# A change to a kernel

A Trainium2 kernel in raw Bass. Each change is traced through the code before it is run; then its result is given, and at the end why.

## The inputs

From the reference program:

~~~python
D_MODEL = 1024
BATCH = 1
SEQ = 256
DEPTH = 2
GRID_W = 64
CTX_LEN = 256
NORM_EPS = 1e-6
RW_HEAD_DIM = 64
RW_DIM = D_MODEL // 2
RW_HEADS = RW_DIM // RW_HEAD_DIM
RW_LORA_W = 32
RW_LORA_A = 32
RW_LORA_G = 96
RW_GN_EPS = 64e-5
RW_COLS = 3 * RW_DIM + 2 * RW_LORA_W + 2 * RW_LORA_A + RW_LORA_G
RW_SPLITS = (RW_DIM, 2 * RW_DIM, 3 * RW_DIM, 3 * RW_DIM + 2 * RW_LORA_W, 3 * RW_DIM + 2 * RW_LORA_W + 2 * RW_LORA_A)
MB_HEAD_DIM = 64
MB_DIM = D_MODEL // 2
MB_HEADS = MB_DIM // MB_HEAD_DIM
MB_GROUPS = 2
MB_STATE = 128
MB_CONV = 5
MB_CHUNK = 128
MB_XBC = MB_DIM + 2 * MB_GROUPS * MB_STATE
MB_COLS = MB_DIM + MB_XBC + 2 * MB_HEADS
MB_SPLITS = (MB_DIM, MB_DIM + MB_XBC)
MIX_IN = RW_COLS + MB_COLS
MIX_OUT = RW_DIM + MB_DIM
NA_HEAD_DIM = 64
NA_HEADS = D_MODEL // NA_HEAD_DIM
NA_KH = 8
NA_KW = 16
NA_QB = 16
NA_KB = 32
D_FF = 2816
N_EXPERTS = 8
TOP_K = 2
CONV_WIDTH = 3
D_CONV = 512
N_DIFF_HEADS = 4
DIFF_QK_DIM = 64
DIFF_V_DIM = 128
N_FOURIER_GROUPS = 8
def setup_inputs(seed=0):
    out = dict(first_inputs(seed))
    for name, value in second_inputs(seed + 1).items():
        if name != "x":
            out[name + "_2"] = value
    return out
def setup_inputs(seed=0):
    import zlib
    import numpy as np
    out = dict(_drawn_inputs(seed))
    spreads = {}
    factors = {'rw_w_up': 5.039,
     'rw_k_k': 2.896,
     'rw_k_a': 2.956,
     'rw_gn_w': 5.097,
     'rw_gn_b': 19.76,
     'mb_conv_b': 4.258,
     'mb_d': 4.603,
     'mb_norm_w': 2.811,
     'na_rpb': 27.257,
     'moe_router_b': 17.977,
     'ctx_2': 3.707,
     'ada_b_2': 5.807,
     'lambda_qk_2': 8.0,
     'subln_g_2': 8.0}
    for name, (base, spread) in spreads.items():
        noise = np.random.default_rng([zlib.crc32(name.encode()), seed]).standard_normal(out[name].shape)
        drawn = base * np.exp(spread * noise) if base else spread * noise
        out[name] = jnp.asarray(drawn.astype(out[name].dtype))
    for name, factor in factors.items():
        out[name] = (out[name] * factor).astype(out[name].dtype)
    return out
~~~

## The kernel

This version passes the check below. Parts that the changes do not touch are left out, as marked.

~~~python
import math
from contextlib import ExitStack
import numpy as np
import concourse.bass as bass
from concourse import mybir
F32 = mybir.dt.float32
ALU = mybir.AluOpType
ACT = mybir.ActivationFunctionType
AX = mybir.AxisListType
P = 128
D = 1024
KT = D // P
# ... lines 13 to 16 left out
CTX, LAT = slice(0, TC), slice(TC, T)
# ... lines 18 to 20 left out
HD = 64
# ... lines 22 to 63 left out
def constants():
# ... lines 65 to 71 left out
    c["head"] = i // HD == t // HD
# ... lines 73 to 152 left out
    def did(self, engine, *names):
        self.count[engine] = self.count.get(engine, 0) + 1
        for name in names:
            assert (engine, name) not in self.values, (engine, name)
            self.values[engine, name] = self.count[engine]
        return 1
    def at(self, engine, name):
        return 1 if self.known is None else self.known[engine, name]
# ... lines 161 to 167 left out
def build(nc, w, out, counts, stop="end"):
    did, at, now = counts.did, counts.at, counts.now
    PE, AC, VE = "tensor", "scalar", "vector"
    PEM, ACM, VEM = "tensor, experts", "scalar, experts", "vector, experts"
    slots, first = plan_slots(w)
    with ExitStack() as ctx:
# ... lines 174 to 178 left out
        def cut(t, start, *dims):
            n = int(np.prod(dims))
            ap = t[:, start:start + n]
            if len(dims) == 2:
                ap = ap.rearrange("p (a b) -> p a b", a=dims[0])
            if len(dims) == 3:
                ap = ap.rearrange("p (a b c) -> p a b c", a=dims[0], b=dims[1])
            if len(dims) == 4:
                ap = ap.rearrange("p (a b c d) -> p a b c d", a=dims[0], b=dims[1], c=dims[2])
            return ap
# ... lines 189 to 198 left out
        bank = [ctx.enter_context(nc.psum_tensor(f"bank{b}", [P, 512], F32))[:, :] for b in range(8)]
# ... lines 200 to 212 left out
        pe_done, act_done, vec_done = sem("pe_done"), sem("act_done"), sem("vec_done")
# ... lines 214 to 219 left out
        UNITS = [(d, step if d == 0 else step ^ 1, pg)
# ... lines 221 to 270 left out
        ar = [take(m, 2, 256) for m in ("arena", "h")]
        bh, kh = take("arena", 2, P), take("arena", 2, P)
        sin_ = [take(m, 2, P) for m in ("arena", "h")]
        bkt = [take(m, 4, P) for m in ("arena", "h")]
        bb = [take(m, 4, 256) for m in ("k", "h")]
# ... lines 276 to 280 left out
        xs, us = take("mix", 2, P), take("mix", 2, P)
# ... lines 282 to 442 left out
        def _(pe):
# ... lines 444 to 463 left out
            def product(name, s0, n_slots, rhs, sl, banks, before, of=None, then=None):
                n = sl.stop - sl.start
                j = 0
                for s in range(s0, s0 + n_slots):
                    ws = full(s)
                    for t in range(2):
                        b = banks[j % len(banks)]
                        if j >= len(banks):
                            before(j - len(banks))
# ... lines 473 to 484 left out
            def ada_tiles(k, ws, first_k, last_k):
                for t in range(4):
                    i = mm(bank[7][32 * t:32 * t + 2, :], csil[:, 0, k, :], ws[:, 512 * t:512 * t + 512],
                           start=first_k, stop=last_k, skip_group_check=True)
                return i
            def ada_turned(r):
                pe.wait_ge(act_done, at(AC, ("ada rows", r)))
                pick = ident[0:98, :].rearrange("p (t c) -> p t c", c=32)[:, :, 0:2]
                for q in range(4):
                    i = mm(bank[6][:, 8 * q:8 * q + 8], ada_rows[:, q * P:q * P + P], pick,
                           start=True, stop=True, skip_group_check=True)
# ... lines 496 to 505 left out
            squares_in(0, slice(0, T))
# ... lines 507 to 513 left out
            for half in range(2):
                s = first["zg"] + half
                ws = full(s)
                for c in range(NCH):
                    for k in range(KT):
                        if half == 0 and c == 0:
                            normed(0, k)
                        i = mm(bank[2 + c][:, half * 256:half * 256 + 256], aT[:, k, c * P:c * P + P],
                               ws[:, k, :], start=(k == 0), stop=(k == KT - 1),
                               skip_group_check=True)
# ... lines 524 to 526 left out
            for c in range(NCH):
                for k in range(KT):
                    i = mm(bank[6][:, 16 * c:16 * c + 16], aT[:, k, c * P:c * P + P], ws[:, k, :],
                           start=(k == 0), stop=(k == KT - 1), skip_group_check=True)
            i.then_inc(pe_done, did(PE, "dt", ("slot", s)))
            product("xbc", first["xbc"], 4, aT, slice(0, T), [0, 1],
# ... lines 533 to 539 left out
            for c in range(NCH):
                cs_ = slice(c * P, c * P + P)
# ... lines 542 to 545 left out
            for g in range(2):
                for c in range(NCH):
                    cs_ = slice(c * P, c * P + P)
                    i = mm(bank[g][:, c * P:c * P + P], xb[:, 4 + g, cs_], xb[:, 6 + g, cs_],
                           start=True, stop=True, skip_group_check=True)
            i.then_inc(pe_done, did(PE, "gram"))
            pe.wait_ge(vec_done, at(VE, "a_tok"))
            for c in range(NCH):
                for d in range(2):
                    i = mm(bank[6][:, 16 * c + 8 * d:16 * c + 8 * d + 8],
                           const("upper_in" if d == 0 else "lower_in"), a_tok[:, c, d, :],
                           start=True, stop=True, skip_group_check=True)
            i.then_inc(pe_done, did(PE, "cs"))
            u = 0
            for d in range(2):
                for step in range(NCH):
                    c = step if d == 0 else step ^ 1
                    cs_ = slice(c * P, c * P + P)
# ... lines 564 to 568 left out
                    for h in range(8):
                        i = mm(bank[h // 4][:, (h % 4) * P:(h % 4) * P + P],
                               a_tok[:, c, d, h:h + 1].broadcast_to([P, P]),
                               const("upper_in" if d == 0 else "lower_in"),
                               start=True, stop=True, skip_group_check=True)
# ... lines 574 to 577 left out
                    if step:
                        for g in range(2):
                            i = mm(bank[3][:, 256 * g:256 * g + 256], xb[:, 6 + g, cs_],
                                   st_m[:, 256 * g:256 * g + 256], start=True, stop=True,
                                   skip_group_check=True)
                        i.then_inc(pe_done, did(PE, ("y off", u)))
                    pe.wait_ge(vec_done, at(VE, ("mt", u)))
                    for h in range(8):
                        i = mm(bank[2][:, h * HD:h * HD + HD], mt[:, h, :],
                               xdt[:, c, h * HD:h * HD + HD], start=True, stop=True,
                               skip_group_check=True)
                    i.then_inc(pe_done, did(PE, ("y diag", u)))
                    pe.wait_ge(vec_done, at(VE, ("xd2", u)))
                    for g in range(2):
                        i = mm(bank[4][:, 256 * g:256 * g + 256], bt[:, c, g * P:g * P + P],
                               xd2[:, 256 * g:256 * g + 256], start=True, stop=True,
                               skip_group_check=True)
# ... lines 595 to 601 left out
            product("rkv", first["rkv"], 6, aT, slice(0, T), [0, 1],
# ... lines 603 to 631 left out
                    if n >= 2:
                        pe.wait_ge(act_done, at(AC, ("ic", (n - 2) // 4, (n - 2) % 4)))
                    else:
                        pe.wait_ge(vec_done, at(VE, ("w0", 0, 1)))
                    mm(bank[b], upw[64 + 32 * d:96 + 32 * d, j * P:j * P + P],
                       llw[64 + 32 * d:96 + 32 * d, :], start=True, stop=True
                       ).then_inc(pe_done, did(PE, ("ic", d, j)))
                    n += 1
            for j in range(4):
                if j >= 2:
                    pe.wait_ge(act_done, at(AC, ("gate", j - 2)))
                else:
                    pe.wait_ge(vec_done, at(VE, ("w0", 1, 2 + j)))
                mm(bank[j % 2], gup[0:96, j * P:j * P + P], llg[0:96, :], start=True, stop=True
                   ).then_inc(pe_done, did(PE, ("gate", j)))
            for j in range(4):
                pe.wait_ge(vec_done, at(VE, ("kk sq", j)))
                if j == 0:
                    pe.wait_ge(act_done, at(AC, ("vt", 3)))
                mm(bank[4 + j], const("head"), kdka[:, j, :], start=True, stop=True
                   ).then_inc(pe_done, did(PE, ("kk", j)))
            for j in range(4):
                pe.wait_ge(vec_done, at(VE, ("rk", j)))
                if j == 0:
                    pe.wait_ge(vec_done, at(VE, ("kk", 3)))
                mm(bank[4 + j], const("head"), kdka[:, j, :], start=True, stop=True
                   ).then_inc(pe_done, did(PE, ("rk", j)))
            def decays(u):
                d, c, pg = UNITS[u]
                if u >= 2:
                    pe.wait_ge(vec_done, at(VE, ("state", u - 2)))
                elif u == 0:
                    pe.wait_ge(vec_done, at(VE, "bonus"))
                    pe.wait_ge(act_done, at(AC, ("gate", 3)))
                    pe.wait_ge(act_done, at(AC, ("sig", 1, 3)))
                for jj in range(2):
                    j = 2 * pg + jj
                    mm(bank[jj][:, 0:258], sig[d][:, c, j * P:j * P + P],
                       const("decay_f" if d == 0 else "decay_b", 258), start=True, stop=True
                       ).then_inc(pe_done, did(PE, ("decays", u, jj)))
            def by_token(u):
                pe.wait_ge(vec_done, at(VE, ("kh", u)))
                for m in range(4):
# ... lines 675 to 697 stand in the diff
                           start=True, stop=True, skip_group_check=True)
                i.then_inc(pe_done, did(PE, (name, u)))
            def squares(u):
                pe.wait_ge(vec_done, at(VE, ("D0", u)))
                four("E2", u, 7, D_[0], E_[0])
# ... lines 703 to 712 stand in the diff
                if not last:
                    decays(u + 1)
                pe.wait_ge(act_done, at(AC, ("E2", u)))
                pe.wait_ge(vec_done, at(VE, ("TT1", u)))
                four("T2", u, 3, E_[1], T_[0])
                four("TT2", u, 4, T_[0], E_[1])
                pe.wait_ge(act_done, at(AC, ("D2", u)))
                four("E4", u, 7, D_[1], E_[1])
                four("D4", u, 2, E_[1], D_[1])
                if not last:
                    by_token(u + 1)
                pe.wait_ge(act_done, at(AC, ("E4", u)))
                pe.wait_ge(vec_done, at(VE, ("TT2", u)))
                four("T4", u, 3, E_[0], T_[1])
# ... lines 727 to 748 stand in the diff
                        for jj in range(2):
                            mm(bank[0][:, P * jj:P * jj + P], ar[u % 2][:, jj, 0:P],
                               sin_[u % 2][:, jj, :], start=True, stop=False,
                               skip_group_check=True)
                            for q in range(2):
                                h = 4 * pg + 2 * jj + q
                                i = mm(bank[0][:, P * jj + HD * q:P * jj + HD * q + HD],
                                       kb[u % 2][:, 2 * q + jj, 0:P],
                                       vt[:, c, h * HD:h * HD + HD],
                                       start=False, stop=True, skip_group_check=True)
                        i.then_inc(pe_done, did(PE, ("x", u)))
                    pe.wait_ge(act_done, at(AC, ("Z", u, lv)))
                    if lv < 2:
                        four(("Tm", lv), u, 3, zt, T_[cur])
                    four(("TTm", lv), u, 4, T_[cur], zt)
                    cur = 1 - cur
                if not last:
                    pe.wait_ge(vec_done, at(VE, ("kb", u + 1, 1)))
                for jj in range(2):
                    mm(bank[5][:, P * jj:P * jj + P], ar[u % 2][:, jj, P:2 * P],
                       sin_[u % 2][:, jj, :], start=(jj == 0), stop=False, skip_group_check=True)
                    for q in range(2):
                        h = 4 * pg + 2 * jj + q
                        mm(bank[5][:, P * jj + HD * q:P * jj + HD * q + HD],
                           kb[u % 2][:, 2 * q + jj, P:2 * P], vt[:, c, h * HD:h * HD + HD],
                           start=False, stop=False, skip_group_check=True)
                pe.wait_ge(act_done, at(AC, ("xs", u)))
                pe.wait_ge(vec_done, at(VE, ("TTm", u, 2)))
                for jj in range(2):
                    for q in range(2):
                        i = mm(bank[1][:, P * jj + HD * q:P * jj + HD * q + HD],
                               TT_[cur][:, 2 * q + jj, :], xs[:, jj, HD * q:HD * q + HD],
                               start=True, stop=True, skip_group_check=True)
                i.then_inc(pe_done, did(PE, ("u", u)))
                if not last:
                    squares(u + 1)
                pe.wait_ge(act_done, at(AC, ("us", u)))
                for jj in range(2):
                    j = 2 * pg + jj
                    mm(bank[6][:, P * jj:P * jj + P], bkt[u % 2][:, jj, :], us[:, jj, :],
                       start=True, stop=False, skip_group_check=True)
                    i = mm(bank[6][:, P * jj:P * jj + P], bkt[u % 2][:, 2 + jj, :],
                           vt[:, c, j * P:j * P + P], start=False, stop=True,
                           skip_group_check=True)
                i.then_inc(pe_done, did(PE, ("s", u)))
                for jj in range(2):
                    for q in range(2):
                        i = mm(bank[5][:, P * jj + HD * q:P * jj + HD * q + HD],
                               bb[u % 2][:, 2 * q + jj, P:2 * P], us[:, jj, HD * q:HD * q + HD],
                               start=False, stop=True, skip_group_check=True)
                i.then_inc(pe_done, did(PE, ("y", u)))
            pe.wait_ge(vec_done, at(VE, "yr norm"))
            for j in range(4):
                turned(("yr turned", j), lambda m: yt[:, m, j * P:j * P + P], 1 + j)
            pe.wait_ge(vec_done, at(VE, "o_rw"))
            product("mix out", first["mix_out"], 4, mix, slice(0, T), [6, 7],
                    lambda j: pe.wait_ge(vec_done, at(VE, ("mix res", j))),
                    then=lambda j: square_in(1, slice(0, T), j))
            def sum_up(g):
                if g >= 2:
                    pe.wait_ge(vec_done, at(VE, ("later", g - 2)))
                for n in (n for n, group in enumerate(GROUP_OF) if group == g):
                    pe.wait_ge(vec_done, at(VE, ("chunk", 2 * n + 1)))
                    o = 4 * (n - GROUP_OF.index(g))
                    for t in range(2):
                        for s in range(2):
                            i = mm(bank[(6 if g < FT - 1 else 0) + g % 2][:, o + 2 * t + s:o + 2 * t + s + 1],
                                   sums[n % SUMS][:, s, t * P:t * P + P], const("ones", 1),
                                   start=True, stop=True, skip_group_check=True)
                i.then_inc(pe_done, did(PE, ("summed", g)))
            for j in range(FT):
                for i_, kind in enumerate(("ffn1", "ffn3")):
                    s = first[kind, j // 2]
                    ws = full(s)
                    if j >= 2 and i_ == 0:
                        pe.wait_ge(vec_done, at(VE, ("gu", j - 2)))
                    t = j % 2
# ... lines 826 to 834 left out
            for n in range(KT):
# ... lines 836 to 845 left out
                if n:
                    square_in(2, slice(0, T), n - 1)
            sum_up(FT + KT - 1)
            square_in(2, slice(0, T), KT - 1)
# ... lines 850 to 854 left out
            product("k1", first["qkv"] + 4, 4, aT, slice(0, T), [1, 2],
# ... lines 856 to 870 left out
            def scores(u):
                j, qt = NA_UNITS[u]
                for q in range(2):
                    hp = slice(64 * q, 64 * q + 64)
                    if u >= 2:
                        pe.wait_ge(act_done, at(AC, ("exp1", u - 2, q)))
                    i = mm(bank[2 * (u % 2) + q], q1[hp, j, qt * P:qt * P + P], k1[hp, j, :],
# ... lines 878 to 885 left out
            def values(u):
# ... lines 887 to 889 left out
                for q in range(2):
                    pe.wait_ge(act_done, at(AC, ("pt1", u, q)))
                    hd, o = 2 * j + q, 128 * (u % 2) + 64 * q
                    for m in range(NCH):
                        i = mm(bank[6][:, o:o + HD], pt[u % 2][q][:, m, :], v1[:, m, hd * HD:hd * HD + HD],
                               start=(m == 0), stop=(m == NCH - 1), skip_group_check=True)
# ... lines 896 to 924 left out
            product("na out", first["na_out"], 4, o1, slice(0, TL), [4, 5],
# ... lines 926 to 928 left out
            for c in range(2):
                for k in range(KT):
                    if c == 0:
                        normed(3, k)
                    i = mm(bank[1][:, 8 * c:8 * c + 8], aT[:, k, TC + c * P:TC + c * P + P],
                           ws[:, k, :], start=(k == 0), stop=(k == KT - 1), skip_group_check=True)
# ... lines 935 to 942 left out
            mm(bank[6][:, 0:8], const("upper"), chosen[:, 0, :], start=True, stop=True,
               skip_group_check=True)
            mm(bank[6][:, 8:16], const("upper"), chosen[:, 1, :], start=True, stop=False,
               skip_group_check=True)
            mm(bank[6][:, 8:16], const("ones"), chosen[:, 0, :], start=False, stop=True,
               skip_group_check=True)
            for c in range(2):
                i = mm(bank[6][:, 16:24], const("ones"), chosen[:, c, :], start=(c == 0),
                       stop=(c == 1), skip_group_check=True)
# ... lines 952 to 960 left out
            with pe.Fori(0, blocks) as e:
                pe.wait_ge(ve_moe, e * vper + at(VEM, "P"))
                pe.wait_ge(pe_moe, e * per + now(PEM))
                for f in range(KT):
                    for c in range(2):
                        i = mm(bank[6 + f // 4][:, (f % 4) * P:(f % 4) * P + P],
                               atok[:, c, f * P:f * P + P], pm[:, c, :], start=(c == 0), stop=(c == 1),
                               skip_group_check=True)
# ... lines 969 to 988 left out
                for q in range(4):
                    for half in range(2):
# ... lines 991 to 993 left out
                        for k in range(FT // 2):
                            i = mm(bank[4 + q // 2][:, 256 * (q % 2):256 * (q % 2) + 256],
                                   Gm[:, 11 * half + k, :], ws[:, k, :], start=(half + k == 0),
                                   stop=(half * k == 10), skip_group_check=True)
                        i.then_inc(pe_moe, did(PEM, ("slot", i0), *([("y", q)] if half else [])))
                for f in range(KT):
                    if f % 4 == 0:
                        pe.wait_ge(ac_moe, e * aper + at(ACM, ("y", f // 4)))
                    i = mm(bank[f // 2][:, 256 * (f % 2):256 * (f % 2) + 256], yp[:, f * P:f * P + P],
                           pgt, start=True, stop=True, skip_group_check=True)
# ... lines 1004 to 1050 left out
            def scores2(w_):
                hd, qt = DIFF_UNITS[w_]
                for cp in range(2):
                    hp = slice(64 * cp, 64 * cp + 64)
                    if w_ >= 2:
                        pe.wait_ge(act_done, at(AC, ("exp2", w_ - 2, cp)))
                    i = mm(bank[2 * (w_ % 2) + cp], q2[hp, hd, qt * P:qt * P + P], k2[hp, hd, :],
# ... lines 1058 to 1064 left out
            def values2(w_):
# ... lines 1066 to 1070 left out
                for m in range(NCH):
                    i = mm(bank[6 + w_ % 2][:, o:o + P], pt2[:, w_ % 2, m, :], v2[:, m, hd * P:hd * P + P],
                           start=(m == 0), stop=(m == NCH - 1), skip_group_check=True)
# ... lines 1074 to 1121 left out
            for c in range(2):
                for g in range(0, KT, 2):
                    if n >= 2:
                        pe.wait_ge(act_done, at(AC, ("fab", n - 2)))
                    for m in range(2):
                        if c == 0:
                            normed(9, g + m)
                        i = mm(bank[2 + n % 2][:, 256 * m:256 * m + 256],
                               aT[:, g + m, TC + c * P:TC + c * P + P], const("cs128", 256),
                               start=True, stop=True, skip_group_check=True)
# ... lines 1132 to 1147 left out
        def _(ac):
# ... lines 1149 to 1190 left out
            def copy(name, dst, src, scale=1.0):
                act(dst, src, ACT.Copy, scale=scale).then_inc(act_done, did(AC, name))
            def ada_rows_out(r):
                copy(("ada rows", r), ada_rows, bank[7][0:98, :])
# ... lines 1195 to 1199 left out
            for k in range(KT):
                square(0, slice(0, T), k)
            norm(0, slice(0, T))
# ... lines 1203 to 1206 left out
            for j in range(8):
                ac.wait_ge(pe_done, at(PE, ("xbc", j)))
                copy(("xbc", j), xpad[:, j, :, 2:TC + 2],
# ... lines 1210 to 1239 left out
            for j in range(14):
# ... lines 1241 to 1244 left out
                copy(("rkv", j), zpad[j % 4][0:m, :, 1:TC + 1],
                     bank[j % 2][0:m, :].rearrange("p (s t) -> p s t", s=2))
            for c in range(NCH):
                ac.wait_ge(pe_done, at(PE, ("vt", c)))
                copy(("vt", c), vt[:, c, :], bank[4 + c])
# ... lines 1250 to 1252 left out
            act(llg[0:96, :], llg[0:96, :], ACT.Sigmoid).then_inc(act_done, did(AC, "lg"))
            for d in range(2):
                for c in range(NCH):
                    ac.wait_ge(vec_done, at(VE, ("w0", d, c)))
                    act(sig[d][:, c, :], sig[d][:, c, :], ACT.Sigmoid
                        ).then_inc(act_done, did(AC, ("sig", d, c)))
            for d in range(2):
                for j in range(4):
                    ac.wait_ge(pe_done, at(PE, ("ic", d, j)))
                    act(ic[d][:, j, :], bank[2 + j % 2], ACT.Sigmoid, bias=col("rw_a0", 4 * d + j)
                        ).then_inc(act_done, did(AC, ("ic", d, j)))
            for j in range(4):
                ac.wait_ge(pe_done, at(PE, ("gate", j)))
                copy(("gate", j), gate[:, j, :], bank[j % 2])
            for j in range(4):
                ac.wait_ge(vec_done, at(VE, ("kk var", j)))
                act(tmpB, tmpA, ACT.Sqrt).then_inc(act_done, did(AC, ("kk root", j)))
            def decays(u):
                for jj in range(2):
                    ac.wait_ge(pe_done, at(PE, ("decays", u, jj)))
                    act(ex[u % 2][:, jj, :], bank[jj][:, 0:258], ACT.Exp
                        ).then_inc(act_done, did(AC, ("ex", u, jj)))
                    act(ei[:, jj, :], bank[jj][:, 0:P], ACT.Exp, scale=-1.0
                        ).then_inc(act_done, did(AC, ("ei", u, jj)))
            def out_of(name, u, b, dst):
                ac.wait_ge(pe_done, at(PE, (name, u)))
                copy((name, u), dst, cut(bank[b], 0, 4, P))
            decays(0)
            out_of("bkt", 0, 5, bkt[0])
            out_of("E2", 0, 7, E_[1])
            out_of("D2", 0, 2, D_[1])
            for u in range(len(UNITS)):
                last = u + 1 == len(UNITS)
                if not last:
                    decays(u + 1)
                out_of("E4", u, 7, E_[0])
                out_of("D4", u, 2, D_[0])
                if not last:
                    out_of("bkt", u + 1, 5, bkt[(u + 1) % 2])
                out_of("E8", u, 7, E_[1])
                for lv in range(3):
                    ac.wait_ge(pe_done, at(PE, (("Z", lv), u)))
                    copy(("Z", u, lv), zt, cut(bank[7], 0, 4, P))
                ac.wait_ge(pe_done, at(PE, ("x", u)))
                copy(("xs", u), xs, cut(bank[0], 0, 2, P))
                ac.wait_ge(pe_done, at(PE, ("u", u)))
                copy(("us", u), us, cut(bank[1], 0, 2, P))
                if not last:
                    out_of("E2", u + 1, 7, E_[1])
                    out_of("D2", u + 1, 2, D_[1])
            ac.wait_ge(vec_done, at(VE, "yr var"))
            act(small[:, 96:128], small[:, 64:96], ACT.Sqrt).then_inc(act_done, did(AC, "yr root"))
            for j in range(4):
                ac.wait_ge(pe_done, at(PE, ("yr turned", j)))
                act(mix[:, j, :], bank[1 + j], ACT.Identity, scale=col("rw_gn_w", j),
                    bias=col("rw_gn_b", j)).then_inc(act_done, did(AC, ("gn", j)))
            squares_after(1, slice(0, T), "mix res")
            norm(1, slice(0, T))
            for j in range(FT):
                ac.wait_ge(pe_done, at(PE, ("ffn1", "tile", j)))
                if j >= 2:
                    ac.wait_ge(vec_done, at(VE, ("gu", j - 2)))
                act(sg[j % 2], bank[2 * (j % 2)], ACT.Silu).then_inc(act_done, did(AC, ("sg", j)))
            squares_after(2, slice(0, T), "ffn res")
            norm(2, slice(0, T))
            for j in range(KT):
                ac.wait_ge(pe_done, at(PE, ("q1", j)))
                copy(("q1", j), q1[:, j, :], bank[1 + j % 2][:, 0:TL], HD ** -0.5)
            for j in range(KT):
                ac.wait_ge(pe_done, at(PE, ("k1", j)))
                copy(("k1", j), k1[:, j, :], bank[1 + j % 2])
            for n in range(16):
                ac.wait_ge(pe_done, at(PE, ("v1", n)))
                copy(("v1", n), v1[:, n % 4, 256 * (n // 4):256 * (n // 4) + 256],
                     bank[3 + n % 2][:, 0:256])
            def weights(u):
                for q in range(2):
                    ac.wait_ge(vec_done, at(VE, ("m1", u, q)))
                    act(pr[u % 2][q], bank[2 * (u % 2) + q], ACT.Exp, bias=negmax[:, u, q:q + 1],
                        accum_out=esum[:, u, q:q + 1]).then_inc(act_done, did(AC, ("exp1", u, q)))
            weights(0)
            for u in range(len(NA_UNITS)):
                if u + 1 < len(NA_UNITS):
                    weights(u + 1)
                for q in range(2):
                    ac.wait_ge(pe_done, at(PE, ("pt1", u, q)))
                    copy(("pt1", u, q), pt[u % 2][q], cut(bank[4 + q], 0, NCH, P))
            for k in range(KT):
                ac.wait_ge(vec_done, at(VE, ("centre", 13, k)))
                square(13, CTX, k)
            for k in range(KT):
                if k == 4:
                    root(13, CTX)
# ... lines 1346 to 1350 left out
            for n in range(4):
                ac.wait_ge(pe_done, at(PE, ("atok", n)))
                copy(("atok", n), atok[:, n // 2, 512 * (n % 2):512 * (n % 2) + 512], bank[2 + n])
# ... lines 1354 to 1384 left out
            for j in range(16):
                ac.wait_ge(pe_done, at(PE, ("in2", j)))
                src = bank[2 + j % 2][:, 0:TL]
                if j < 8:
                    copy(("in2", j), (gb if j < 4 else gc)[:, j % 4, :], src)
                elif j < 12:
                    copy(("in2", j), vp[:, j - 8, 1:TL + 1], src)
                else:
                    copy(("in2", j), q2[:, j - 12, :], src, HD ** -0.5)
            for j in range(4):
                ac.wait_ge(pe_done, at(PE, ("k2", j)))
                copy(("k2", j), k2[:, j, :], bank[2 + j % 2])
            for n in range(8):
                ac.wait_ge(pe_done, at(PE, ("v2", n)))
                copy(("v2", n), v2[:, n % 4, 256 * (n // 4):256 * (n // 4) + 256],
# ... lines 1400 to 1412 left out
            for w_ in range(len(DIFF_UNITS)):
# ... lines 1414 to 1416 left out
                copy(("pt2", w_), pt2[:, w_ % 2, :, :], cut(bank[4 + w_ % 2], 0, NCH, P))
# ... lines 1418 to 1423 left out
            copy("o_attn 0", mix[:, 4:8, TC:TC + P], cut(bank[0], 0, 4, P), col("subln_g_2", 0))
# ... lines 1425 to 1432 left out
            for n in range(8):
                ac.wait_ge(pe_done, at(PE, ("fab", n)))
                copy(("fab", n), fab[:, n // 4, 2 * (n % 4):2 * (n % 4) + 2, :],
                     bank[2 + n % 2].rearrange("p (a b) -> p a b", a=2))
            for g in range(KT):
                ac.wait_ge(pe_done, at(PE, ("fm", g)))
                copy(("fm", g), mix[:, g, LAT], bank[4 + g % 2][:, 0:TL])
# ... lines 1440 to 1446 left out
        def _(ve):
# ... lines 1448 to 1545 left out
            norm(0, slice(0, T))
# ... lines 1547 to 1585 left out
            for d in range(2):
                for c in range(NCH):
                    V.tensor_tensor(cut(xdt[:, c, :], 0, 8, HD), cut(xt[:, c, :], 0, 8, HD),
                                    wide(dtv[:, c, d, :][:, :, None], 8, HD), ALU.mult
                                    ).then_inc(vec_done, did(VE, ("xdt", d, c)))
                for step in range(NCH):
                    c = step if d == 0 else step ^ 1
                    last = P - 1 if d == 0 else 0
# ... lines 1594 to 1601 left out
                    for half in range(2):
                        tot = cut(bank[half], 0, 4, P)[:, :, last]
# ... lines 1604 to 1614 left out
                    V.tensor_tensor(cut(xd2, 0, 8, HD), cut(xdt[:, c, :], 0, 8, HD),
                                    wide(dcs[:, :, None], 8, HD), ALU.mult
# ... lines 1617 to 1622 left out
                    if step:
                        if step == 1 and d == 0:
                            ve.wait_ge(act_done, at(AC, "ecs"))
                        op(("off", u), V.tensor_tensor(
                            cut(dec_t, 0, 8, HD), cut(bank[3], 0, 8, HD),
                            wide(ecs[:, c, d, :][:, :, None], 8, HD), ALU.mult))
                        op(("y2", u), V.tensor_tensor(ym[:, c, :], ym[:, c, :], dec_t[:, 0:512], ALU.add))
                        op(("st", u), V.tensor_tensor(cut(st_m, 0, 8, HD), cut(st_m, 0, 8, HD),
                                                      wide(etot[:, :, None], 8, HD), ALU.mult))
# ... lines 1632 to 1638 left out
            for c in range(NCH):
                op(("dx", c), V.tensor_tensor(cut(tmp[:, c, :], 0, 8, HD), cut(xt[:, c, :], 0, 8, HD),
                                              wide(row("mb_d", 8)[:, :, None], 8, HD), ALU.mult))
# ... lines 1642 to 1681 left out
                    V.tensor_tensor(sig[d][:, c, :], bank[c % 2], w0row[:, RW * d:RW * d + RW], ALU.add
                                    ).then_inc(vec_done, did(VE, ("w0", d, c)))
            for j in range(4):
                op(("kk 0", j), V.tensor_scalar(kk[:, j, :], k_[:, j, :], col("rw_k_k", j), None, ALU.mult))
                op(("kk sq", j), V.tensor_tensor(kdka[:, j, :], kk[:, j, :], kk[:, j, :], ALU.mult))
            for j in range(4):
                ve.wait_ge(pe_done, at(PE, ("kk", j)))
                op(("kk var", j), V.tensor_scalar(tmpA, bank[4 + j], 1e-24, None, ALU.max))
                ve.wait_ge(act_done, at(AC, ("kk root", j)))
                op(("kk rstd", j), V.reciprocal(tmpA, tmpB))
                op(("kk", j), V.tensor_tensor(kk[:, j, :], kk[:, j, :], tmpA, ALU.mult))
            for d in range(2):
                for j in range(4):
                    ve.wait_ge(act_done, at(AC, ("ic", d, j)))
                    op(("kd 0", d, j), V.tensor_scalar(kd[d][:, j, :], ic[d][:, j, :], col("rw_k_a", j),
                                                       small[:, 16 + j:17 + j], ALU.mult, ALU.add))
                    op(("kd", d, j), V.tensor_tensor(kd[d][:, j, :], kd[d][:, j, :], k_[:, j, :], ALU.mult))
                    op(("b", d, j), V.tensor_tensor(ic[d][:, j, :], ic[d][:, j, :], kk[:, j, :], ALU.mult))
            for j in range(4):
                op(("rk 0", j), V.tensor_scalar(kdka[:, j, :], kd[0][:, j, :], col("rw_r_k", j), None, ALU.mult))
                op(("rk 1", j), V.scalar_tensor_tensor(kdka[:, j, :], kd[1][:, j, :], col("rw_r_k", 4 + j),
                                                       kdka[:, j, :], ALU.mult, ALU.add))
                op(("rk", j), V.tensor_tensor(kdka[:, j, :], kdka[:, j, :], r_[:, j, :], ALU.mult))
            for j in range(4):
                ve.wait_ge(pe_done, at(PE, ("rk", j)))
                V.tensor_tensor(bonus[:, j, :], bank[4 + j], v_[:, j, :], ALU.mult
                                ).then_inc(vec_done, did(VE, "bonus" if j == 3 else ("bonus", j)))
            op("state 0", V.memset(state, 0.0))
            def decayed(u):
                d, c, pg = UNITS[u]
                js, cs_, e = slice(2 * pg, 2 * pg + 2), slice(c * P, c * P + P), ex[u % 2]
                ve.wait_ge(act_done, at(AC, ("ei", u, 1)))
                V.scalar_tensor_tensor(ar[u % 2][:, :, 0:P], kk[:, js, cs_], -1.0, e[:, :, P:2 * P],
                                       ALU.mult, ALU.mult).then_inc(vec_done, did(VE, ("ar a", u)))
                V.tensor_tensor(ar[u % 2][:, :, P:2 * P], r_[:, js, cs_], e[:, :, 0:P], ALU.mult
                                ).then_inc(vec_done, did(VE, ("ar r", u)))
                V.tensor_tensor(bh, ic[d][:, js, cs_], ei, ALU.mult
                                ).then_inc(vec_done, did(VE, ("bh", u)))
                V.tensor_tensor(kh, kd[d][:, js, cs_], ei, ALU.mult
                                ).then_inc(vec_done, did(VE, ("kh", u)))
                for jj in range(2):
                    V.tensor_scalar(sin_[u % 2][:, jj, :], state[:, 4 * d + 2 * pg + jj, :],
                                    e[:, jj, 256:257], None, ALU.mult
# ... lines 1725 to 1738 stand in the diff
            diag = wide(const("diag16")[:, None, :], 4, P)
            eye = wide(ident[:, None, :], 4, P)
            def diagonal(u):
                ve.wait_ge(vec_done, now(VE))
                if u:
                    ve.wait_ge(pe_done, at(PE, (("TTm", 1), u - 1)))
                V.tensor_tensor(E_[0], bb[u % 2][:, :, 0:P], diag, ALU.mult
                                ).then_inc(vec_done, did(VE, ("E0", u)))
                op(("D0", u), V.tensor_tensor(D_[0], dm[u % 2], diag, ALU.mult))
                V.tensor_tensor(T_[0], D_[0], eye, ALU.add).then_inc(vec_done, did(VE, ("T1", u)))
            def first_tt(u):
                if u:
                    ve.wait_ge(pe_done, at(PE, ("u", u - 1)))
                op(("TT1", u), V.tensor_tensor(TT_[0], E_[0], eye, ALU.add))
            def add(name, src, dst, b):
                V.tensor_tensor(dst, src, cut(bank[b], 0, 4, P), ALU.add
                                ).then_inc(vec_done, did(VE, name))
            decayed(0)
            masked(0, 0)
            masked(0, 1)
            masked_a(0, 0)
            masked_a(0, 1)
            diagonal(0)
            first_tt(0)
            for u, (d, c, pg) in enumerate(UNITS):
                last = u + 1 == len(UNITS)
                for power, i in ((2, 0), (4, 1), (8, 0)):
                    ve.wait_ge(pe_done, at(PE, (f"T{power}", u)))
                    add((f"T{power}", u), T_[i], T_[1 - i], 3)
                    ve.wait_ge(pe_done, at(PE, (f"TT{power}", u)))
                    add((f"TT{power}", u), TT_[i], TT_[1 - i], 4)
# ... lines 1770 to 1790 stand in the diff
                        V.tensor_tensor(bm, dm[u % 2], off, ALU.mult
                                        ).then_inc(vec_done, did(VE, ("bm", u, lv + 1)))
                        ve.wait_ge(pe_done, at(PE, (("Tm", lv), u)))
                        add(("Tm", u, lv), T_[cur], T_[1 - cur], 3)
                    ve.wait_ge(pe_done, at(PE, (("TTm", lv), u)))
                    add(("TTm", u, lv), TT_[cur], TT_[1 - cur], 4)
# ... lines 1797 to 1802 stand in the diff
                for jj in range(2):
                    V.scalar_tensor_tensor(state[:, 4 * d + 2 * pg + jj, :], stt_[:, jj, :],
                                           ex[u % 2][:, jj, 257:258], const("head"), ALU.mult, ALU.mult
                                           ).then_inc(vec_done, did(VE, ("state 1" if jj else "state 0", u)))
                ve.wait_ge(pe_done, at(PE, ("y", u)))
                y_ = yt[:, c, 256 * pg:256 * pg + 256]
                if d == 0:
                    V.tensor_copy(y_, bank[5][:, 0:256]).then_inc(vec_done, did(VE, ("state", u)))
                else:
                    V.tensor_tensor(y_, y_, bank[5][:, 0:256], ALU.add
                                    ).then_inc(vec_done, did(VE, ("state", u)))
                ve.wait_ge(vec_done, now(VE))
            yh = yt.rearrange("p c (h n) -> p (c h) n", n=HD)
            sq = cut(ring_t, 8192, 32, HD)
            m_, v_h, rt_ = small[:, 32:64], small[:, 64:96], small[:, 96:128]
            op("yr sum", V.tensor_reduce(m_, yh, AX.X, ALU.add))
            op("yr mean", V.tensor_scalar(m_, m_, 1.0 / HD, None, ALU.mult))
            op("yr centre", V.tensor_tensor(yh, yh, wide(m_[:, :, None], 32, HD), ALU.subtract))
            op("yr sq", V.tensor_tensor(sq, yh, yh, ALU.mult))
            op("yr ss", V.tensor_reduce(v_h, sq, AX.X, ALU.add))
            op("yr var", V.tensor_scalar(v_h, v_h, 1.0 / HD, GN_EPS, ALU.mult, ALU.add))
            ve.wait_ge(act_done, at(AC, "yr root"))
            op("yr rstd", V.reciprocal(m_, rt_))
            op("yr norm", V.tensor_tensor(yh, yh, wide(m_[:, :, None], 32, HD), ALU.mult))
            for j in range(4):
                ve.wait_ge(act_done, at(AC, ("gn", j)))
                op(("gn bonus", j), V.tensor_tensor(mix[:, j, :], mix[:, j, :], bonus[:, j, :], ALU.add))
                V.tensor_tensor(mix[:, j, :], mix[:, j, :], gate[:, j, :], ALU.mult
                                ).then_inc(vec_done, did(VE, "o_rw" if j == 3 else ("o_rw", j)))
            ve.wait_ge(again_in, 2 * 16)
            for j in range(KT):
                ve.wait_ge(pe_done, at(PE, ("mix out", j)))
                residual("mix res", j, bank[6 + j % 2], (0, 0, 2), (0, 1))
            norm(1, slice(0, T))
            products_by_partition(0)
            for j in range(FT):
                ve.wait_ge(act_done, at(AC, ("sg", j)))
                ve.wait_ge(pe_done, at(PE, ("ffn3", "tile", j)))
                V.tensor_tensor(G[:, j, :], sg[j % 2], bank[2 * (j % 2) + 1], ALU.mult
                                ).then_inc(vec_done, did(VE, ("gu", j)))
                if j:
                    columns_out(j - 1)
                products_by_partition(j + 1)
# ... lines 1846 to 1853 left out
            norm(2, slice(0, T))
# ... lines 1855 to 1870 left out
            def output(u):
                j, qt = NA_UNITS[u]
                ve.wait_ge(pe_done, at(PE, ("o1", u)))
                V.tensor_tensor(cut(otok[:, qt, :], j * P, 2, HD), cut(bank[6], 128 * (u % 2), 2, HD),
                                wide(rsum[:, u, :][:, :, None], 2, HD), ALU.mult
# ... lines 1876 to 2119 left out
~~~

## The check

Each version is built for the chip and then run in the instruction-level simulator with its race detector on. The run must end, and the outputs must be finite and agree with the reference within bounds. A version can fail by a data race, a semaphore race, a deadlock, NaN or inf, wrong values, a read of memory that it has not written, or a refusal by the build. The simulator fills memory that was never written with NaN and refuses most reads of bytes that still belong to an earlier tile. The race detector takes semaphore waits and drains, with what follows from them, as order. Queue order serves between TensorE's matmuls and transposes, except in the row-tile case below; on another engine it does not order a compute instruction's write after an earlier compute instruction's read, whatever the distance. It also counts as data races, when nothing orders them, two engines on one PSUM bank and 32-partition quadrant, reads included; two matmuls from different row tiles of one tiling mode into one bank and quadrant; and two Pool instructions in which different Q7 cores both read or both write the same 16 partitions, the cores being counted from each operand's start partition. A wait on an engine's compute instruction covers its earlier compute instructions. Most reads of SBUF or PSUM bytes last written under another tensor's name are refused, padding included.

## Change 1, to the kernel above

~~~diff
--- before.py
+++ after.py
@@ -675,23 +675,23 @@
                     i = nc.tensor.transpose(bank[5][:, m * P:m * P + P],
                                             (bh if m < 2 else kh)[:, m % 2, :], ident)
                 i.then_inc(pe_done, did(PE, ("bkt", u)))
-            def grams(u, q):
-                hp = slice(64 * q, 64 * q + 64)
-                if q:
-                    pe.wait_ge(act_done, at(AC, ("bkt", u)))
+            def grams(u):
+                pe.wait_ge(act_done, at(AC, ("bkt", u)))
                 for jj in range(2):
-                    mm(bank[(6, 1)[q]][:, 256 * jj:256 * jj + 256], bh[hp, jj, :],
-                       ar[u % 2][hp, jj, :], start=True, stop=True, skip_group_check=True)
-                    i = mm(bank[(0, 5)[q]][:, 256 * jj:256 * jj + 256], kh[hp, jj, :],
-                           ar[u % 2][hp, jj, :], start=True, stop=True, skip_group_check=True)
-                i.then_inc(pe_done, did(PE, ("grams", u, q)))
-            def gram_a(u, q):
-                hp = slice(64 * q, 64 * q + 64)
-                pe.wait_ge(vec_done, at(VE, ("bb", u, q)))
+                    for banks, src in (((6, 1), bh), ((0, 5), kh)):
+                        for q in range(2):
+                            hp = slice(64 * q, 64 * q + 64)
+                            i = mm(bank[banks[q]][:, 256 * jj:256 * jj + 256], src[hp, jj, :],
+                                   ar[u % 2][hp, jj, :], start=True, stop=True, skip_group_check=True)
+                i.then_inc(pe_done, did(PE, ("grams", u)))
+            def grams_a(u):
+                pe.wait_ge(vec_done, at(VE, ("bb", u, 1)))
                 for jj in range(2):
-                    i = mm(bank[(6, 1)[q]][:, P * jj:P * jj + P], ar[u % 2][hp, jj, 0:P],
-                           bh[hp, jj, :], start=True, stop=True, skip_group_check=True)
-                i.then_inc(pe_done, did(PE, ("A", u, q)))
+                    for q in range(2):
+                        hp = slice(64 * q, 64 * q + 64)
+                        i = mm(bank[(6, 1)[q]][:, P * jj:P * jj + P], ar[u % 2][hp, jj, 0:P],
+                               bh[hp, jj, :], start=True, stop=True, skip_group_check=True)
+                i.then_inc(pe_done, did(PE, ("A", u)))
             def four(name, u, b, lhs, rhs):
                 for m in range(4):
                     i = mm(bank[b][:, m * P:m * P + P], lhs[:, m, :], rhs[:, m, :],
@@ -703,10 +703,8 @@
                 four("D2", u, 2, E_[0], D_[0])
             decays(0)
             by_token(0)
-            grams(0, 0)
-            grams(0, 1)
-            gram_a(0, 0)
-            gram_a(0, 1)
+            grams(0)
+            grams_a(0)
             squares(0)
             for u, (d, c, pg) in enumerate(UNITS):
                 last = u + 1 == len(UNITS)
@@ -727,22 +725,20 @@
                 four("TT4", u, 4, T_[1], E_[0])
                 pe.wait_ge(act_done, at(AC, ("D4", u)))
                 four("E8", u, 7, D_[0], E_[0])
-                if not last:
-                    grams(u + 1, 0)
                 pe.wait_ge(act_done, at(AC, ("E8", u)))
                 pe.wait_ge(vec_done, at(VE, ("TT4", u)))
                 four("T8", u, 3, E_[1], T_[0])
                 four("TT8", u, 4, T_[0], E_[1])
                 if not last:
-                    grams(u + 1, 1)
+                    grams(u + 1)
                 cur = 1
                 for lv in range(3):
                     pe.wait_ge(vec_done, at(VE, ("bm", u, lv)))
                     pe.wait_ge(vec_done, at(VE, ("TT8", u) if lv == 0 else ("TTm", u, lv - 1)))
                     four(("Z", lv), u, 7, bm, TT_[cur])
-                    if not last and lv < 2:
-                        gram_a(u + 1, lv)
                     if lv == 2:
+                        if not last:
+                            grams_a(u + 1)
                         pe.wait_ge(vec_done, at(VE, ("sin", u)))
                         if not last:
                             pe.wait_ge(vec_done, at(VE, ("kb", u + 1, 0)))
@@ -1725,14 +1721,14 @@
                                     ).then_inc(vec_done, did(VE, ("sin", u) if jj else ("sin 0", u)))
             def masked(u, q):
                 m_t = const("lower" if UNITS[u][0] else "upper", 256)
-                ve.wait_ge(pe_done, at(PE, ("grams", u, q)))
+                ve.wait_ge(pe_done, at(PE, ("grams", u)))
                 for name, b, dst in (("bb", (6, 1)[q], bb), ("kb", (0, 5)[q], kb)):
                     V.tensor_tensor(dst[u % 2][:, 2 * q:2 * q + 2, :], cut(bank[b], 0, 2, 256),
                                     wide(m_t[:, None, :], 2, 256), ALU.mult
                                     ).then_inc(vec_done, did(VE, (name, u, q)))
             def masked_a(u, q):
                 m_a = const("upper" if UNITS[u][0] else "lower")
-                ve.wait_ge(pe_done, at(PE, ("A", u, q)))
+                ve.wait_ge(pe_done, at(PE, ("A", u)))
                 V.tensor_tensor(dm[u % 2][:, 2 * q:2 * q + 2, :], cut(bank[(6, 1)[q]], 0, 2, P),
                                 wide(m_a[:, None, :], 2, P), ALU.mult
                                 ).then_inc(vec_done, did(VE, ("dm", u, q)))
@@ -1770,21 +1766,14 @@
                     if power == 2 and not last:
                         decayed(u + 1)
                     if power == 4:
-                        if not last:
-                            masked(u + 1, 0)
                         off = wide(const("off32")[:, None, :], 4, P)
                         V.tensor_tensor(bm, dm[u % 2], off, ALU.mult
                                         ).then_inc(vec_done, did(VE, ("bm", u, 0)))
                     ve.wait_ge(vec_done, now(VE))
                 cur = 1
                 for lv in range(3):
-                    if lv == 0 and not last:
-                        masked(u + 1, 1)
-                    if lv:
-                        if not last:
-                            masked_a(u + 1, lv - 1)
-                            if lv == 2:
-                                diagonal(u + 1)
+                    if lv < 2 and not last:
+                        masked(u + 1, lv)
                     if lv < 2:
                         ve.wait_ge(pe_done, at(PE, (("Z", lv), u)))
                         off = wide(const(("off64", "off128")[lv])[:, None, :], 4, P)
@@ -1797,6 +1786,9 @@
                     ve.wait_ge(vec_done, now(VE))
                     cur = 1 - cur
                 if not last:
+                    for q in range(2):
+                        masked_a(u + 1, q)
+                    diagonal(u + 1)
                     first_tt(u + 1)
                 ve.wait_ge(pe_done, at(PE, ("s", u)))
                 op(("s sum", u), V.tensor_tensor(stt_, sin_[u % 2], cut(bank[6], 0, 2, P), ALU.add))
~~~

### Trace

1. Hunks in diff order.
 - Hunk 1 (PE helpers): `grams(u, q)` becomes `grams(u)`, which waits for `("bkt", u)`, writes banks 6, 1, 0, 5 and makes one increment `("grams", u)`. `gram_a` becomes `grams_a(u)`, which waits for `("bb", u, 1)`, writes banks 6 and 1, columns 0:256, and increments `("A", u)`.
 - Hunk 2 (PE prologue): two calls replace four.
 - Hunk 3 (PE loop): all grams of u+1 come after `TT8`; all A products of u+1 come at lv 2, after `Z2`.
 - Hunk 4 (VE helpers): `masked` and `masked_a` wait for the merged names.
 - Hunk 5 (VE loop): `masked(u+1, lv)` runs at lv 0 and 1; the old `masked_a` and `diagonal` calls inside the lv loop go.
 - Hunk 6 (VE loop end): `masked_a(u+1, 0)`, `masked_a(u+1, 1)` and `diagonal(u+1)` now follow the lv loop, before `first_tt(u+1)`.

2. Names and counts. `did` increments once per call and records the name. `("grams", u)` and `("A", u)` are each recorded once per unit and `masked`/`masked_a` look up exactly these. `("bb", u, 1)` is still produced by `masked(u, 1)`. No printed line uses the old three-part names any longer.

3. Row tiles in `grams`. Do the interleaved 64-row matmuls of q=0 and q=1 meet in one bank? For `bh`, q=0 goes to bank 6 and q=1 to bank 1; for `kh`, q=0 goes to bank 0 and q=1 to bank 5. Each bank sees one row tile only, for jj=0 (columns 0:256) and jj=1 (256:512). `grams_a` likewise keeps q=0 in bank 6 and q=1 in bank 1. The Trainium skill's PSUM page names the hazard only for different row tiles in one bank, so the bank tuples settle this.

4. Bank reuse before `grams(u+1)`. Banks 0 and 1 held `decays(u+1)`, read by ACT as `ex` and `ei`. ACT issues these before `out_of("bkt", u + 1, ...)`, and `grams` waits for `("bkt", u+1)`, so they are covered. Bank 5 held the transposes, read by that same `bkt` copy. Bank 6 and bank 5 also held `s` and `y` of u-1, read by VE before `("state", u-1)`, for which `decays(u+1)` waits. For u+1=1 there was no earlier unit. These accesses are ordered.

5. Deadlock in the new order, u=0. PE issues `grams(1)` after `TT8`; its `bkt` wait is on an ACT copy that precedes `E8`, already awaited by PE. VE at lv 0 runs `masked(1, 0)`, then `("Z", 0)`-gated work; at lv 1 `masked(1, 1)`, giving `("bb", 1, 1)`. PE at lv 2 sends `Z2` first, then `grams_a(1)`, whose wait is met by lv 1. VE at lv 2 only needs `TTm 2`, which needs ACT's `("Z", u, 2)` and comes after `x`; `x` needs `sin` and `("kb", 1, 0)`, both earlier on VE. After the loop `masked_a` waits for `A`, already issued on PE. `squares(u+1)` waits for `D0`, which needs `masked_a` and `TTm 1`. No cycle appears.

6. Is the overwrite of bank 6 and bank 1 by `grams_a(1)` safe against `masked`? It waits for `("bb", 1, 1)`, VE's later read of the pair; `("bb", 1, 0)` is earlier on VE and so included. Banks 0 and 5 are not touched. Bank 0 is then written by `x`, behind `("kb", u + 1, 0)`; bank 5 by `y`, behind `("kb", u + 1, 1)`. Both waits are printed and kept.

7. Who reads bank 1 after `grams_a(1)`, and who writes it next? The reader is `masked_a(1, 1)`: `cut(bank[(6, 1)[q]], 0, 2, P)` with q=1, columns 0:256 of bank 1. The next writer is PE's group `mm(bank[1][:, P * jj + HD * q:...], TT_[cur]..., start=True` that ends in `("u", u)`; its four parts cover columns 0:256 exactly. Which wait stands between them on PE? The lines after `grams_a(1)` are the waits for `("sin", 0)`, `("kb", 1, 0)`, `("Z", 0, 2)`, `("kb", 1, 1)`, `("xs", 0)` and `("TTm", 0, 2)`.

8. In the version before, `masked_a(u + 1, 1)` was called at lv 2 on VE, ahead of `add(("TTm", u, 2), ...)`, so the wait for `("TTm", u, 2)` covered the read of bank 1. Now hunk 6 puts that read after the add of `TTm 2`. In VE counts, with N for `("TTm", 0, 2)`, `("dm", 1, 0)` is N+1 and `("dm", 1, 1)` is N+2. PE waits for N only. `sin` and `kb` are smaller still, and the ACT waits `Z` and `xs` depend on PE products, not on `dm`. Nothing orders the `u` matmuls after `masked_a(1, 1)`.

9. Does the reverse order hold? `masked_a` waits for `("A", 1)`, which PE issues before `x` and `u`; that says nothing about `u`. On VE only `first_tt(1)` waits for `("u", 0)`, and it follows the read. So the PE write and the VE read of bank 1 are unordered both ways. After `("TTm", 0, 2)` both can run at once: VE needs two `masked_a` instructions, PE goes straight to `u`. The PSUM page states that such a pair on one bank and quadrant is a `PSUM_COLLISION`, and the bytes overlap as well: A of q=1 could be replaced by `u` before `dm` is made.

10. Is the ACT read of bank 1 also exposed? `copy(("us", u), us, cut(bank[1], 0, 2, P))` waits for `("u", u)` only, so it too is unordered with `masked_a(1, 1)`.

11. Bank 6 is different: `s` writes it after `squares(u + 1)`, which waits for `("D0", u+1)`; `D0` follows both `masked_a` calls on VE. That closes bank 6, but `squares` stands after `u` and so does not help bank 1.

12. Other moved reads. `dm` and `bb` alternate by `u % 2`, and `bm` still reads the other half. `bh` is rewritten by `decayed(u+2)`, which VE issues after `masked_a(u+1, 1)` waited for `A`. `E_[0]`, `D_[0]` and `T_[0]` in `diagonal` are written later than before, behind the same `("TTm", 1)` wait, and PE's later uses wait for `D0`, those of `T_[0]` for `TT1`. The prologue has `masked_a(0, ...)` before any `u` product, so it is free of the fault.

13. Weighing: the fault exists at every u except the last, first at u=0, whatever the timing, because no wait chain joins the two accesses. Wrong values could follow only as a consequence. The race detector is expected to stop the run on bank 1, between the `u` matmuls (or ACT's `us` copy) and VE's `masked_a(1, 1)`.

Verdict before the run: it fails with a data race (chance of passing: 4 in 100).

### Result

The version failed with a data race.

~~~text
PsumBankConflict: PSUM bank conflict (core 0): DVE READ(bank1) and the earlier PE WRITE(bank1) both use PSUM bank 1, partitions 0-31, and nothing orders them: the earlier instruction is PE instruction #772 and engine DVE is only synchronized with PE instructions through #762.
Prior Instruction I-1854 :  PE Matmult out=[dt.float32@bank1_set+192:[[512, 128], [1, 64]]] in=[dt.float32@mix_set+192:[[4096, 128], [1, 64]], dt.float32@ring_set+15744:[[16896, 128], [1, 128]]] start_tensor_calc=True stop_tensor_calc=True tile_size=(128, 128) tile_position=(0, 0)  update:S[pe_done]++1
Current Instruction I-11341 : DVE TensorTensor wait:S[pe_done]>=149 out=[dt.float32@h_set+3584:[[4096, 128], [1, 256]]] in=[dt.float32@bank1_set:[[512, 128], [1, 256]], dt.float32@consts_set+640:[[4292, 128], [0, 2], [1, 128]]] op=AluOpType.mult  update:S[vec_done]++1
~~~

## Trying a fix

Steps 7 to 9 found it. PE #772, writing bank1+192 from mix_set+192, is the `("u", u)` group's last matmul; DVE I-11341 is `masked_a(u + 1, 1)`, likely synchronized through `TTm 2` at #762. PE needs a wait on `("dm", u + 1, 1)`, keeping the merged grams.

~~~diff
--- before.py
+++ after.py
@@ -770,5 +770,5 @@
                            start=False, stop=False, skip_group_check=True)
                 pe.wait_ge(act_done, at(AC, ("xs", u)))
-                pe.wait_ge(vec_done, at(VE, ("TTm", u, 2)))
+                pe.wait_ge(vec_done, at(VE, ("TTm", u, 2) if last else ("dm", u + 1, 1)))
                 for jj in range(2):
                     for q in range(2):
~~~

The count for `("dm", u + 1, 1)` lies above `("TTm", u, 2)`, so one wait covers the add and both `masked_a` reads; the `us` copy follows through `("u", u)`. The new risk is a deadlock, but `dm` needs only `A` and `TTm 2`, both issued by PE before this wait, and `first_tt` waits for `("u", u)` after `dm`. The last unit keeps its old wait. A second fault hidden by the stopped run remains possible. Chance of passing: 92 in 100.

The patched version passed the check.

The run confirms that the new wait orders the `u` matmuls after both `masked_a` reads and that no deadlock follows; the patched version was not run on a chip. The patch cures the fault. The `u` matmuls again follow both reads, as they did before change 1, while the merged grams stay. Calling `masked_a(u + 1, q)` at lv 2 ahead of the `TTm` add would be another place to mend (not run).

## Why change 1 failed

The rule is the checker's and the PSUM page's: two engines on one bank and quadrant must be ordered, reads included. Before the change VE's queue placed the bank 1 read ahead of the add whose count PE awaited, so that wait covered the read as well. The page measures `PSUM_COLLISION` with wrong data on trn2, so overlap would harm a chip (not run).

The trace in hindsight. The verdict before the run was right. Steps 7, 8 and 9 decide the case and hold: the waits of the `u` group stop at the add, and the two `masked_a` instructions are the next to increment on VE. The message names the PE and VE pair, not the second exposure in step 10, ACT's `us` copy beside the `masked_a` read. In the patched version that copy is ordered too, because it waits for `("u", u)`, which now follows `("dm", u + 1, 1)`. Step 11's closing of bank 6 through `("D0", u+1)` holds by the code, but the pass does not test it alone: the new wait also puts both `masked_a` reads ahead of `s`.

To carry over. When a PSUM read is moved later past an instruction whose completion another engine waits for, find the next uses of that bank by other engines, reads included, and check that some chain of waits still orders each of them after the moved read.
